# A change to a kernel

A Trainium2 kernel in Tile. Each change is traced through the code before it is run; then its result is given, and at the end why.

## The inputs

From the reference program:

~~~python
D_MODEL = 1024
BATCH = 1
SEQ = 256
DEPTH = 2
GLA_HEADS = 4
GLA_DK = 128
GLA_DV = 128
GLA_QK = GLA_HEADS * GLA_DK
GLA_V = GLA_HEADS * GLA_DV
GLA_GATE_RANK = 16
GLA_GATE_NORM = 16.0
GLA_CHUNK = 64
GMLP_GROUPS = 4
GMLP_GROUP_CH = 128
GMLP_WIDTH = GMLP_GROUPS * GMLP_GROUP_CH
GMLP_CHUNK = 128
MOBA_HEADS = 4
MOBA_HD = 128
MOBA_W = MOBA_HEADS * MOBA_HD
MOBA_BLOCK = 256
MOBA_TOPK = 3
MOBA_QBLOCK = 64
ROPE_THETA = 500000.0
ROPE_DIMS = MOBA_HD // 4
N_BRANCH = 3
BRANCH_W = 512
D_FF = 4 * D_MODEL
IN_COLS = 2 * GLA_QK + 2 * GLA_V + GLA_GATE_RANK + 2 * GMLP_WIDTH + 3 * MOBA_W + N_BRANCH * D_MODEL
DEEPNORM_ALPHA = (2 * DEPTH) ** 0.25
DEEPNORM_BETA = (8 * DEPTH) ** -0.25
LN_EPS = 1e-5
RMS_EPS = 1e-6
kernel_name = 'hybrid_gla_gmlp_moba_deepnorm'
_drawn_inputs = setup_inputs
def setup_inputs(seed: int = 0) -> dict:
    key = jax.random.key(seed)
    ks = jax.random.split(key, 20)
    L, D = DEPTH, D_MODEL
    nrm = lambda k, shape, s: jax.random.normal(k, shape, jnp.float32) * s
    offset = jax.random.randint(ks[1], (BATCH, 1), 0, 1024, dtype=jnp.int32)
    return {
        'x': nrm(ks[0], (BATCH, SEQ, D), 1.0),
        'positions': offset + jnp.arange(SEQ, dtype=jnp.int32)[None, :],
        'w_in': nrm(ks[2], (L, D, IN_COLS), D ** -0.5),
        'w_gate_up': nrm(ks[3], (L, GLA_GATE_RANK, GLA_QK), GLA_GATE_RANK ** -0.5),
        'b_gate': nrm(ks[4], (L, GLA_QK), 0.1),
        'gla_norm_w': 1.0 + nrm(ks[5], (L, GLA_DV), 0.02),
        'gmlp_ln_g': 1.0 + nrm(ks[6], (L, GMLP_WIDTH), 0.02),
        'gmlp_ln_b': nrm(ks[7], (L, GMLP_WIDTH), 0.02),
        'gmlp_w_s': nrm(ks[8], (L, GMLP_GROUPS, GMLP_CHUNK, GMLP_CHUNK), 0.5 * GMLP_CHUNK ** -0.5),
        'gmlp_b_s': 1.0 + nrm(ks[9], (L, GMLP_GROUPS, GMLP_CHUNK), 0.1),
        'w_branch': nrm(ks[10], (L, N_BRANCH, BRANCH_W, D), BRANCH_W ** -0.5),
        'w_out': nrm(ks[11], (L, D, D), DEEPNORM_BETA * D ** -0.5),
        'ln1_g': 1.0 + nrm(ks[12], (L, D), 0.02),
        'ln1_b': nrm(ks[13], (L, D), 0.02),
        'w_ff1': nrm(ks[14], (L, D, D_FF), D ** -0.5),
        'w_ff2': nrm(ks[15], (L, D_FF, D), DEEPNORM_BETA * D_FF ** -0.5),
        'ln2_g': 1.0 + nrm(ks[16], (L, D), 0.02),
        'ln2_b': nrm(ks[17], (L, D), 0.02),
    }
def setup_inputs(seed=0):
    import zlib
    import numpy as np
    out = dict(_drawn_inputs(seed))
    spreads = {}
    factors = {'w_gate_up': 3.166,
     'b_gate': 7.951,
     'gla_norm_w': 26.077,
     'gmlp_ln_g': 48.112,
     'gmlp_ln_b': 48.605,
     'gmlp_b_s': 3.113}
    for name, (base, spread) in spreads.items():
        noise = np.random.default_rng([zlib.crc32(name.encode()), seed]).standard_normal(out[name].shape)
        drawn = base * np.exp(spread * noise) if base else spread * noise
        out[name] = __import__('jax').numpy.asarray(drawn.astype(out[name].dtype))
    for name, factor in factors.items():
        out[name] = (out[name] * factor).astype(out[name].dtype)
    return out
~~~

## The kernel

This version passes the check below. Parts that the changes do not touch are left out, as marked.

~~~python
from contextlib import ExitStack
import numpy as np
import concourse.bass as bass
import concourse.tile as tile
from concourse import mybir
from concourse._compat import with_exitstack
F32 = mybir.dt.float32
F32R = mybir.dt.float32r
I32 = mybir.dt.int32
U8 = mybir.dt.uint8
AF = mybir.ActivationFunctionType
OP = mybir.AluOpType
AX = mybir.AxisListType
D = 1024
# ... lines 15 to 17 left out
NT = 2
H = 4
C_GQ, C_GK, C_GV, C_GG, C_LR, C_U, C_V, C_MQ, C_MK, C_MV, C_GL = (
    0, 512, 1024, 1536, 2048, 2064, 2576, 3088, 3600, 4112, 4624)
IN_COLS = 7696
ALPHA = (2 * L) ** 0.25
LN_EPS = 1e-5
RMS_EPS = 1e-6
SCALE = 128 ** -0.5
NEG = -3.0e38
# ... lines 28 to 34 stand in the diff
        self.first = self.last = None
class Unit:
    def __init__(self, pe, post, uses):
        self.pe, self.post, self.uses, self.start = pe, post, uses, None
@with_exitstack
def block_kernel(ctx, tc, ins, out):
    nc = tc.nc
    ctx.enter_context(tc.manual_schedule())
    sb = ctx.enter_context(tc.tile_pool(name="sb", bufs=1))
    psum = ctx.enter_context(tc.tile_pool(name="psum", bufs=1, space=bass.MemoryType.PSUM))
    def sbt(tag, width, name, bufs=1, dt=F32):
        return sb.tile([128, width], dt, tag=tag, name=name, bufs=bufs)
    def pbank(tag, name):
        return psum.tile([128, 512], F32, tag=tag, name=name, bufs=4)
    def v3(t, n):
        return t.rearrange("p (a b) -> p a b", a=n)
    x_in = ins["x"][0]
    xres = [sbt(f"xr{t}", D, f"xr{t}") for t in range(NT)]
    def load_x(t):
        for h in range(2):
            sl = slice(h * 512, (h + 1) * 512)
            nc.sync.dma_start(xres[t][:, sl], x_in[t * 128:(t + 1) * 128, sl])
    load_x(0)
    pieces = []
    units = []
    def piece(src, a, n):
        p = Piece(src, (a, n))
# ... lines 62 to 97 stand in the diff
        nc.gpsimd.memset(moba_mask[:, 128:256], 1)
        yield
        for h in range(H):
            nc.vector.tensor_scalar(gla_mask[:, h * 128:(h + 1) * 128], jp, 0.0, None, op0=OP.is_ge)
            nc.vector.memset(gla_mask[0:64, h * 128 + 64:(h + 1) * 128], 0)
        for c0 in (0, 256):
            nc.vector.tensor_scalar(moba_mask[:, c0:c0 + 128], jp, 0.0, None, op0=OP.is_le)
        yield
    def rope_tables():
        pos_i = sbt("PT", 384, "posi", bufs=2).bitcast(I32)[:32, :256]
        pos = ins["positions"]
        nc.sync.dma_start(pos_i, bass.AP(tensor=pos.tensor, offset=pos.offset, ap=[[0, 32], [1, 256]]))
        inv = sbt("inv", 1, "inv")
        nc.sync.dma_start(inv[:32], ins["rope_inv"])
        yield
        yield
        w = sbt("Rbl", 1024, "ropew")[:32].rearrange("p (a b) -> p a b", a=4)
        ang, kk, r = w[:, 0], w[:, 1], w[:, 2]
        nc.vector.tensor_copy(ang, pos_i)
        nc.vector.tensor_scalar(ang, ang, inv[:32], None, op0=OP.mult)
        TWO_PI = 2 * np.pi
        c1 = 6.28125
        rem = TWO_PI - c1
        c2 = float((np.array([rem], np.float32).view(np.uint32) & np.uint32(0xFFFFF000)).view(np.float32)[0])
        c3 = float(np.float32(rem - c2))
        magic = 12582912.0
        for tab, quarter in ((ctab, 0.25), (stab, 0.0)):
            nc.vector.tensor_scalar(kk, ang, float(np.float32(1.0 / TWO_PI)), quarter, op0=OP.mult, op1=OP.add)
            nc.vector.tensor_scalar(kk, kk, magic, None, op0=OP.add)
            nc.vector.tensor_scalar(kk, kk, magic, None, op0=OP.subtract)
            nc.vector.scalar_tensor_tensor(r, kk, -c1, ang, op0=OP.mult, op1=OP.add)
            nc.vector.scalar_tensor_tensor(r, kk, -c2, r, op0=OP.mult, op1=OP.add)
            nc.vector.scalar_tensor_tensor(r, kk, -c3, r, op0=OP.mult, op1=OP.add)
            if quarter:
                nc.vector.tensor_scalar(r, r, float(np.float32(np.pi / 2)), None, op0=OP.add)
            lim = 3.1415925
            nc.vector.tensor_scalar(r, r, lim, -lim, op0=OP.min, op1=OP.max)
            nc.scalar.activation(tab, r, AF.Sin)
            yield
        nc.vector.tensor_scalar(stab[0:16], stab[0:16], -1.0, None, op0=OP.mult)
# ... lines 138 to 140 left out
    def transpose_split(src, dst_hi, dst_lo, t, half):
        p = pbank("pw", "pT")
        for k in range(4):
            nc.tensor.transpose(p[:, k * 128:(k + 1) * 128], src[:, (half * 4 + k) * 128:(half * 4 + k + 1) * 128], ident)
        sl = (slice(None), slice(half * 4, half * 4 + 4), slice(t * 128, (t + 1) * 128))
        nc.scalar.copy(dst_hi[sl], v3(p, 4))
        nc.vector.tensor_tensor(dst_lo[sl], v3(p, 4), dst_hi[sl].bitcast(F32), op=OP.subtract)
    def residual_norm(t, acc, lnp, dst, final=False):
        g, b = lnp
        xr = xres[t]
        st = sbt("st", 12, "st", bufs=2)
        mv = sbt("mv", 3, "mvar", bufs=2)
        for h in range(2):
            sl = slice(h * 512, (h + 1) * 512)
# ... lines 155 to 160 left out
        for h in range(2):
            sl = slice(h * 512, (h + 1) * 512)
            nc.vector.scalar_tensor_tensor(xr[:, sl], xr[:, sl], mv[:, 0:1], g[:, sl], op0=OP.subtract, op1=OP.mult)
        for h in range(2):
            sl = slice(h * 512, (h + 1) * 512)
# ... lines 166 to 173 left out
        hi, lo = dst()
        for h in range(2):
            transpose_split(xr, hi, lo, t, h)
    def acc_w(o, p, x, cs, k0, start, stop):
        hi, lo = x
        n = p.shape[0]
        for i in range(n):
            k = k0 + i
            tr = [(p.hi[:, i, cs], hi[:, k, :]), (p.hi[:, i, cs], lo[:, k, :]), (p.lo[:, i, cs], hi[:, k, :])]
            for j, (w, a) in enumerate(tr):
                nc.tensor.matmul(o, w, a, start=start and i == 0 and j == 0, stop=stop and i == n - 1 and j == 2)
    def acc_s(o, b, i, x, k, t, cs, start, stop):
        hi, lo = x
        ts = slice(t * 128, (t + 1) * 128)
        tr = [(hi[:, k, ts], b.hi[:, i, cs]), (hi[:, k, ts], b.lo[:, i, cs]), (lo[:, k, ts], b.hi[:, i, cs])]
        for j, (a, w) in enumerate(tr):
            nc.tensor.matmul(o, a, w, start=start and j == 0, stop=stop and j == 2)
# ... lines 191 to 200 left out
    def build_layer(l, xT):
        w_in = ins["w_in"][l].rearrange("(k p) c -> p k c", p=128)
        st = {}
        def params_a():
            lng = sbt("Rke", 1024, "lng")
            for i, nm in enumerate(("gmlp_ln_g", "gmlp_ln_b")):
                a = ins[nm][l]
                nc.sync.dma_start(lng[:, i * 512:(i + 1) * 512],
                                    bass.AP(tensor=a.tensor, offset=a.offset, ap=[[0, 128], [1, 512]]))
            ws = sbt("RkT", 1024, "ws")
# ... lines 211 to 223 stand in the diff
                a = ins[f"ln{which}_{nm}"][l]
                t = sbt(tag, 1024, f"ln{nm}")
                nc.sync.dma_start(t, bass.AP(tensor=a.tensor, offset=a.offset, ap=[[0, 128], [1, 1024]]))
                r.append(t)
            return r
        def gmlp_v_post(t):
# ... lines 230 to 232 left out
            yield
            for _ in range(2 if t else 6):
                yield
            s6 = sbt("st", 12, "st", bufs=2)
            mv = sbt("mv", 3, "mvar", bufs=2)
            nc.vector.bn_stats(s6[:, 0:6], vs)
            nc.vector.bn_aggr(mv[:, 0:2], s6[:, 0:6])
            rstd_of(mv[:, 2:3], mv[:, 1:2], LN_EPS)
            nc.vector.scalar_tensor_tensor(vs, vs, mv[:, 0:1], st["lng"][:, 0:512], op0=OP.subtract, op1=OP.mult)
            yield
            nc.vector.scalar_tensor_tensor(vs, vs, mv[:, 2:3], st["lng"][:, 512:], op0=OP.mult, op1=OP.add)
        def gmlp_ws():
# ... lines 245 to 255 stand in the diff
            tmp = {}
# ... lines 257 to 263 stand in the diff
                                     start=True, stop=True)
                tmp[t] = sbt("Rz" if t else "Rt", 1024, "vs")[:, :512]
                nc.vector.tensor_tensor(tmp[t], p, st["ws"][:, 512:], op=OP.add)
                yield
            for t in range(NT):
                ts = slice(t * 128, (t + 1) * 128)
                y = v3(tmp[t], 4)
                nc.vector.tensor_tensor(y, y, u[:, :, ts], op=OP.mult)
                nc.scalar.copy(bh[:, :, ts], y)
# ... lines 273 to 280 stand in the diff
            for i in range(2):
# ... lines 282 to 288 stand in the diff
                    nc.scalar.activation(e[:, h], pj, AF.Abs, bias=st["bg"][:, h:h + 1])
                    nc.vector.tensor_scalar(m[:, h], pj, st["bg"][:, h:h + 1], 0.0, op0=OP.add, op1=OP.min)
            yield
            ef, mf = e.rearrange("p a b -> p (a b)"), m.rearrange("p a b -> p (a b)")
            nc.scalar.activation(ef, ef, AF.Exp, scale=-1.0)
            nc.scalar.activation(ef, ef, AF.Ln, bias=1.0)
            yield
            nc.vector.tensor_tensor(mf, mf, ef, op=OP.subtract)
            bc = v3(sbt("Rke", 1024, "bcum"), 4)
            for h in range(H):
# ... lines 299 to 304 stand in the diff
            bc = st["bc"].rearrange("p a b -> p (a b)")
            q, k, v = st["gq"], st["gk"], st["gv"]
            e1 = sbt("Rt", 1024, "ep")
            nc.scalar.activation(e1, bc, AF.Exp, scale=1.0 / 16.0)
            yield
            nc.vector.scalar_tensor_tensor(q, q, SCALE, e1, op0=OP.mult, op1=OP.mult)
# ... lines 311 to 314 left out
            nc.vector.tensor_tensor(ke.rearrange("p (a b) -> p a b", b=64), b64[:, :, 63:64].to_broadcast([128, 16, 64]),
                                    b64, op=OP.subtract)
            yield
            nc.scalar.activation(ke, ke, AF.Exp, scale=1.0 / 16.0)
            nc.scalar.activation(bc, bc, AF.Exp, scale=-1.0 / 16.0)
            yield
            nc.vector.tensor_tensor(ke, ke, k, op=OP.mult)
# ... lines 322 to 333 left out
            q3, k3 = v3(q, 4), v3(k, 4)
            for t in range(NT):
                p = pbank("ps", "pat")
                ts = slice(t * 128, (t + 1) * 128)
# ... lines 338 to 340 left out
            yield
            sts = sbt("RS", 1536, "states")
            v4 = v.rearrange("p (t h d) -> p t h d", t=2, h=4)
            for n in range(3):
                t, rows = n // 2, slice((n % 2) * 64, (n % 2) * 64 + 64)
                p = pbank("ps", "pkv")
                for h in range(H):
                    nc.tensor.matmul(p[:, h * 128:(h + 1) * 128], kT4[rows, t, h, :], v4[rows, t, h, :], start=True, stop=True)
                cur = sts[:, n * 512:(n + 1) * 512]
                if n == 0:
                    nc.scalar.copy(cur, p)
                else:
                    for h in range(H):
                        sl = slice(h * 128, (h + 1) * 128)
                        nc.vector.scalar_tensor_tensor(cur[:, sl], sts[:, (n - 1) * 512 + h * 128:(n - 1) * 512 + (h + 1) * 128],
                                                       dec[:, h * 4 + n:h * 4 + n + 1], p[:, sl], op0=OP.mult, op1=OP.add)
# ... lines 357 to 401 stand in the diff
            x = st[nm].rearrange("p (a b) -> p a b", a=4)[:32]
            w = sbt("Rbl", 1024, "ropet")[:32]
            w3 = v3(w, 4)
            nc.vector.stream_shuffle(w, st[nm][:32], [(i + 16) % 32 for i in range(32)])
            nc.vector.tensor_tensor(w3, w3, stab[:, None, :].to_broadcast([32, 4, 256]), op=OP.mult)
            yield
            nc.vector.tensor_tensor(x, x, ctab[:, None, :].to_broadcast([32, 4, 256]), op=OP.mult)
            nc.vector.tensor_tensor(x, x, w3, op=OP.add)
            yield
        def moba_main():
            q3, k3 = v3(st["mq"], 4), v3(st["mk"], 4)
            v4 = st["mv"].rearrange("p (t h d) -> p t h d", t=2, h=4)
            hd = [dict() for _ in range(H)]
            def scores(h):
                p = pbank("ps", "psc")
                nc.tensor.matmul(p[:, 0:128], q3[:, h, 0:128], k3[:, h, 0:128], start=True, stop=True)
                nc.tensor.matmul(p[:, 128:384], q3[:, h, 128:256], k3[:, h, :], start=True, stop=True)
# ... lines 419 to 426 left out
            def expo(h):
                s, m = hd[h]["s"], hd[h]["m"]
                for t, sl in enumerate((slice(0, 128), slice(128, 384))):
                    nc.scalar.activation(s[:, sl], s[:, sl], AF.Exp, bias=m[:, 2 + t:3 + t], scale=SCALE,
                                         accum_out=m[:, 4 + t:5 + t])
# ... lines 432 to 442 left out
            def pv(h):
                pt = hd[h]["pt"]
                if h == 0:
                    assert "gla_done" in st
                    st["c"] = (v3(sbt("Rgv", 1024, "ch").bitcast(F32R), 4), v3(sbt("RkT", 1024, "cl").bitcast(F32R), 4))
                ch, cl = st["c"]
                p = pbank("ps", "ppv")
                nc.tensor.matmul(p[:, 0:128], v4[:, 0, h, :], pt[:, 0:128], start=True, stop=True)
                nc.tensor.matmul(p[:, 128:256], v4[:, 0, h, :], pt[:, 128:256], start=True, stop=False)
                nc.tensor.matmul(p[:, 128:256], v4[:, 1, h, :], pt[:, 256:384], start=False, stop=True)
                nc.scalar.copy(ch[:, h], p[:, 0:256])
                nc.vector.tensor_tensor(cl[:, h], p[:, 0:256], ch[:, h].bitcast(F32), op=OP.subtract)
            for i in range(H + 3):
                for f, d in ((pv, 3), (trans, 2), (scores, 0), (expo, 1)):
                    if 0 <= i - d < H:
                        f(i - d)
                if i - 1 == H - 1:
                    st["exps_done"] = True
                yield
                if i < H:
                    yield
# ... lines 464 to 474 stand in the diff
                        def pe(t=t, nm=nm, bb=bb, kh=kh):
                            if kh == 0:
                                st["ps_" + nm, t] = pbank("ps", "pS" + nm)
                            for k in range(kh * 4, kh * 4 + 4):
                                acc_s(st["ps_" + nm, t], bb[k // 2], k % 2, xT(), k, t, slice(0, 512), k == 0, k == 7)
                        add_unit(bb[kh * 2:kh * 2 + 2], pe, (lambda t=t, fin=fin: fin(t)) if kh else None)
        def fin_v(t):
# ... lines 482 to 485 left out
            side.append(g)
        def fin_copy(nm, tag):
            def fin(t):
                if t == 0:
                    st[nm] = sbt(tag, 1024, nm)
                nc.scalar.copy(st[nm][:, t * 512:(t + 1) * 512], st["ps_" + nm, t])
            return fin
        st["fin_v"] = fin_v
        st["fin_gv"] = fin_copy("gv", "Rgv")
        st["fin_mv"] = fin_copy("mv", "Rbh")
        def w_units(c0, ntile, post):
            for j in range(ntile // 2):
                bb = w_pieces(w_in, c0 + j * 256, 256)
                for kh in range(2):
                    def pe(b=bb[kh], j=j, kh=kh):
                        for i in range(2):
                            m = 2 * j + i
                            if kh == 0:
                                st["pw", c0, m] = pbank("pw", "pW")
                            acc_w(st["pw", c0, m][:, :256], b, xT(), slice(i * 128, (i + 1) * 128), kh * 4, kh == 0, kh == 1)
                    def po(j=j):
                        for i in range(2):
# ... lines 508 to 514 stand in the diff
                side.append(gmlp_ws())
            nc.scalar.activation(v3(st["u"], 4)[:, m], p, AF.Gelu)
# ... lines 517 to 529 stand in the diff
                    st["G"] = v3(sbt("G", 6144, "gates"), 24)
                G = st["G"]
                i = br * 8 + m
                if br == 1:
                    nc.scalar.activation(G[:, i], p, AF.Sigmoid)
                    return
                if "sig_from" not in st:
                    if st.get("exps_done"):
                        raw = sorted(st["raw"])
                        for a in raw:
                            nc.scalar.activation(G[:, a], G[:, a], AF.Sigmoid)
                        st["sig_from"] = True
                    else:
                        st.setdefault("raw", []).append(i)
                        nc.scalar.copy(G[:, i], p)
                        return
                nc.scalar.activation(G[:, i], p, AF.Sigmoid)
            return post
        w_units(C_GL + 1024, 8, post_gl(1))
        def branch_units(br, key, post):
            wb = ins["w_branch"][l][br].rearrange("(k p) c -> p k c", p=128)
            for j in range(4):
                b = w_pieces(wb, j * 256, 256, 4)[0]
                def pe(b=b, j=j):
                    for i in range(2):
                        st["pb", br, 2 * j + i] = pbank("pw", "pB")
                        acc_w(st["pb", br, 2 * j + i][:, :256], b, st[key], slice(i * 128, (i + 1) * 128), 0, True, True)
                def po(j=j):
                    for i in range(2):
                        post(2 * j + i, st["pb", br, 2 * j + i][:, :256])
                add_unit([b], pe, po)
        def post_bb(m, p):
# ... lines 562 to 573 stand in the diff
                    st[nm] = sbt(tag, 1024, nm)
                nc.scalar.copy(v3(st[nm], 4)[:, m], p)
# ... lines 576 to 581 stand in the diff
        w_units(C_MK, 4, post_copy("mk", "Rv", lambda: rope("mk")))
        s_units(["mv"], [C_MV])
        first_gl = len(units)
        w_units(C_GL, 8, post_gl(0))
        units[first_gl].start = lambda: side.append(moba_main())
        w_units(C_GL + 2048, 8, post_gl(2))
        def post_ba(m, p):
            G = st["G"]
            g = G[:, m]
            nc.vector.tensor_tensor(g, p, g, op=OP.mult)
            nc.gpsimd.tensor_tensor(G[:, 8 + m], G[:, 8 + m], g, op=OP.add)
        branch_units(0, "a", post_ba)
        mT = new_xT("X", 4096)
        def post_bc(m, p):
            G = st["G"]
            g = G[:, 16 + m]
            hi, lo = mT()
# ... lines 599 to 609 left out
        def out_units(bl, acc_of, x_of, start0, fin, j0=0):
# ... lines 611 to 615 left out
            def unit(t, js, hfs, post=None):
                def pe():
                    for j in js:
                        for hf in hfs:
                            mm(t, j, hf)
                add_unit([bl[j] for j in js], pe, post)
# ... lines 622 to 634 left out
        def fin_of(which, dst, final=False):
            def fin(t, hf):
                if hf == 0:
                    st["fin", t] = residual_norm(t, st["acc", which, t], st[f"ln{which}"], dst, final)
                next(st["fin", t])
                if hf == 1:
                    side.append(st["fin", t])
# ... lines 642 to 647 left out
        units[first_out].start = ln1_load
        wf1 = ins["w_ff1"][l].rearrange("(k p) c -> p k c", p=128)
        wf2 = ins["w_ff2"][l].rearrange("(k p) c -> p k c", p=128)
# ... lines 651 to 653 left out
        def new_h(j):
            t = sbt(htags[j % 5], 1024, "h").bitcast(F32R)
            st["h", j] = (v3(t[:, :512], 2), v3(t[:, 512:], 2))
        fb = [w_pieces(wf1, j * 256, 256) for j in range(NS)]
        for t in range(NT):
            for j in range(NS):
                def pe(j=j, t=t):
                    p = st["pf", j, t] = pbank("pw", "pF")
                    for k in range(8):
# ... lines 663 to 669 stand in the diff
                        yield
                        if t == 0:
                            new_h(j)
                        hi, lo = st["h", j]
                        p = pbank("pw", "pFT")
                        for i in range(2):
                            nc.tensor.transpose(p[:, i * 128:(i + 1) * 128], r[:, i * 128:(i + 1) * 128], ident)
                        ts = slice(t * 128, (t + 1) * 128)
                        pv = v3(p[:, :256], 2)
                        nc.scalar.copy(hi[:, :, ts], pv)
                        nc.vector.tensor_tensor(lo[:, :, ts], pv, hi[:, :, ts].bitcast(F32), op=OP.subtract)
                    g = tr()
                    next(g)
                    side.append(g)
                add_unit(fb[j], pe, post)
        def ff1_units(j):
            bb = w_pieces(wf1, j * 256, 256)
            for kh in range(2):
                def pe(b=bb[kh], kh=kh):
                    for i in range(2):
                        if kh == 0:
                            st["pf", j, i] = pbank("pw", "pF")
                        acc_w(st["pf", j, i][:, :256], b, x1T(), slice(i * 128, (i + 1) * 128), kh * 4, kh == 0, kh == 1)
                def post():
# ... lines 694 to 700 stand in the diff
                        nc.vector.tensor_tensor(lo[:, i], r, hi[:, i].bitcast(F32), op=OP.subtract)
                add_unit([bb[kh]], pe, post if kh else None)
        def ff2_units(j):
            bb = [piece(wf2[:, 2 * j + i:2 * j + i + 1, :], 1, 1024) for i in range(2)]
            for i in range(2):
                def pe(i=i):
                    for t in range(NT):
                        acc = acc_of(2)(t)
                        for hf in range(2):
                            acc_s(acc[hf], bb[i], 0, st["h", j], i, t, slice(hf * 512, (hf + 1) * 512), j == 0 and i == 0, False)
                add_unit([bb[i]], pe)
        first_ff = len(units)
# ... lines 713 to 717 left out
        units[first_ff].start = ln2_load
        xN = new_xT("X", 4096)
        b2 = [piece(wf2[:, k:k + 1, :], 1, 1024) for k in range(2 * (NF - NS), 2 * NF)]
        first_b2 = len(units)
        out_units(b2, acc_of(2), lambda j: (st["h", NF - NS + j // 2], j % 2), False, fin_of(2, xN, l == L - 1))
# ... lines 723 to 740 stand in the diff
            if p.first is None:
                p.first = i
            p.last = i
    assert all(a.first <= b.first for a, b in zip(pieces, pieces[1:]))
    hi_at, lo_at = {}, {}
# ... lines 746 to 752 stand in the diff
        prev = s
        hi_at.setdefault(max(s, -1), []).append(p)
        lo_at.setdefault(max(min(s + 1, p.first), s, -1), []).append(p)
    loaded = [0]
    def load_upto(n):
        while loaded[0] < min(n, len(pieces)):
            start_load(pieces[loaded[0]])
            loaded[0] += 1
    taken = [0]
    rank = {id(p): n for n, p in enumerate(pieces)}
    def take_lo():
        split_lo(pieces[taken[0]])
        taken[0] += 1
        load_upto(taken[0] + RAW_BUFS)
    def splits(i):
        for p in hi_at.get(i, []):
            while taken[0] <= rank[id(p)] - RAW_BUFS:
# ... lines 770 to 772 left out
            while taken[0] <= rank[id(p)]:
                take_lo()
    def advance():
        for g in list(side):
            try:
# ... lines 778 to 789 stand in the diff
        advance()
        splits(i)
        u.pe()
        if u.post:
            u.post()
    while side:
        advance()
_INS = ['x', 'positions', 'w_in', 'w_gate_up', 'b_gate', 'gla_norm_w', 'gmlp_ln_g', 'gmlp_ln_b', 'gmlp_w_s', 'gmlp_b_s',
# ... lines 798 to 816 left out
~~~

## The check

Each version is built for the chip and then run in the instruction-level simulator with its race detector on. The run must end, and the outputs must be finite and agree with the reference within bounds. A version can fail by a data race, a semaphore race, a deadlock, NaN or inf, wrong values, a read of memory that it has not written, or a refusal by the build. The simulator fills memory that was never written with NaN and refuses most reads of bytes that still belong to an earlier tile. Tile gives a tile its slot at its first write; tiles of one tag take their slots in the order in which the code first writes them, while other ready work may be reordered; a deadlock over slots is found when the kernel is built. The race detector takes semaphore waits and drains, with what follows from them, as order. Queue order serves between TensorE's matmuls and transposes, except in the row-tile case below; on another engine it does not order a compute instruction's write after an earlier compute instruction's read, whatever the distance. It also counts as data races, when nothing orders them, two engines on one PSUM bank and 32-partition quadrant, reads included; two matmuls from different row tiles of one tiling mode into one bank and quadrant; and two Pool instructions in which different Q7 cores both read or both write the same 16 partitions, the cores being counted from each operand's start partition. A wait on an engine's compute instruction covers its earlier compute instructions. Most reads of SBUF or PSUM bytes last written under another tensor's name are refused, padding included.

## Change 1, to the kernel above

~~~diff
--- before.py
+++ after.py
@@ -28,7 +28,7 @@
 RAW_BUFS = 4
 SPLIT_BUFS = 9
 LEAD = 7
-WARM = 8
+WARM = 10
 class Piece:
     def __init__(self, src, shape):
         self.src, self.shape = src, shape
@@ -62,36 +62,43 @@
         pieces.append(p)
         return p
     def start_load(p):
-        p.raw = v3(sbt("wraw", 1024, "wraw", bufs=RAW_BUFS), p.shape[0])
+        n = p.shape[0] * p.shape[1]
+        p.raw = v3(sbt("wraw", 1024, "wraw", bufs=RAW_BUFS)[:, :n], p.shape[0])
         nc.sync.dma_start(p.raw, p.src)
     def split_hi(p):
-        p.hi = v3(sb.tile([128, 1024], F32R, tag="whi", name="whi", bufs=SPLIT_BUFS), p.shape[0])
+        n = p.shape[0] * p.shape[1]
+        p.hi = v3(sb.tile([128, 1024], F32R, tag="whi", name="whi", bufs=SPLIT_BUFS)[:, :n], p.shape[0])
         nc.scalar.copy(p.hi, p.raw)
     def split_lo(p):
-        p.lo = v3(sb.tile([128, 1024], F32R, tag="wlo", name="wlo", bufs=SPLIT_BUFS), p.shape[0])
+        n = p.shape[0] * p.shape[1]
+        p.lo = v3(sb.tile([128, 1024], F32R, tag="wlo", name="wlo", bufs=SPLIT_BUFS)[:, :n], p.shape[0])
         nc.vector.tensor_tensor(p.lo, p.raw, p.hi.bitcast(F32), op=OP.subtract)
     def add_unit(uses, pe, post=None):
         units.append(Unit(pe, post, uses))
     side = []
     jp = sb.tile([128, 128], I32, tag="jp", name="jp")
     nc.gpsimd.iota(jp, pattern=[[1, 128]], base=0, channel_multiplier=-1)
+    wtile = sbt("PT", 384, "warmt", bufs=2)[:, :128]
+    nc.vector.memset(wtile, 0.0)
+    warm = psum.tile([128, 512], F32, tag="pw", name="warm", bufs=4)
+    for _ in range(WARM):
+        nc.tensor.matmul(warm[:, :128], wtile, wtile, start=True, stop=True)
     ident = sbt("ident", 128, "ident")
     nc.vector.tensor_scalar(ident, jp, 0.0, None, op0=OP.is_equal)
     tril_t = sbt("trilt", 128, "trilt")
     nc.vector.tensor_scalar(tril_t, jp, 0.0, None, op0=OP.is_ge)
-    warm = psum.tile([128, 512], F32, tag="pw", name="warm", bufs=4)
-    for _ in range(WARM):
-        nc.tensor.matmul(warm[:, :128], ident, ident, start=True, stop=True)
     half_c = sbt("halfc", 1, "halfc")
     nc.gpsimd.memset(half_c, -0.5)
-    mean_c = sbt("meanc", 1, "meanc")
-    nc.gpsimd.memset(mean_c, 1.0 / 128.0)
+    wgx = sb.tile([80, 512], F32R, tag="wgx", name="wgx")
+    lrx = sb.tile([80, 256], F32R, tag="lrx", name="lrx")
     gla_mask = sb.tile([128, 512], U8, tag="glam", name="glam")
     moba_mask = sb.tile([128, 384], U8, tag="mobam", name="mobam")
     scan_mask = sbt("scanm", 256, "scanm")
     ctab = sb.tile([32, 256], F32, tag="ctab", name="ctab")
     stab = sb.tile([32, 256], F32, tag="stab", name="stab")
     def late_consts():
+        nc.gpsimd.memset(wgx.bitcast(F32), 0.0)
+        nc.gpsimd.memset(lrx.bitcast(F32), 0.0)
         nc.gpsimd.memset(scan_mask, 1.0)
         for n in range(4):
             nc.gpsimd.memset(scan_mask[:, n * 64:n * 64 + 1], 0.0)
@@ -211,13 +218,16 @@
             nc.sync.dma_start(v3(ws[:, :512], 4), ins["gmlp_w_s"][l].rearrange("g t s -> t g s"))
             a = ins["gmlp_b_s"][l]
             nc.sync.dma_start(ws[:, 512:], bass.AP(tensor=a.tensor, offset=a.offset, ap=[[0, 128], [1, 512]]))
-            wg = sb.tile([16, 512], F32, tag="wg", name="wg")
-            nc.sync.dma_start(wg, ins["w_gate_up"][l])
+            rs = sbt("RS", 1536, "wst")
+            wst, wg, st["wgtmp"] = rs[:, :512], rs[:, 512:1024], rs[:, 1024:]
+            for r in (0, 32, 64):
+                nc.sync.dma_start(wg[r:r + 16], ins["w_gate_up"][l])
             bg = sbt("bg", 4, "bg")
             nc.sync.dma_start(bg, ins["b_gate"][l].rearrange("(h p) -> p h", p=128))
-            nw = sbt("nw", 1, "nw")
-            nc.sync.dma_start(nw, ins["gla_norm_w"][l].rearrange("(p o) -> p o", o=1))
-            st.update(lng=lng, ws=ws, wg=wg, bg=bg, nw=nw)
+            nw = sbt("nw", 128, "nw")
+            a = ins["gla_norm_w"][l]
+            nc.sync.dma_start(nw, bass.AP(tensor=a.tensor, offset=a.offset, ap=[[0, 128], [1, 128]]))
+            st.update(lng=lng, ws=ws, wst=wst, wgraw=wg, bg=bg, nw=nw)
         def params_ln(which):
             r = []
             for nm, tag in (("g", "Rt"), ("b", "Rz")):
@@ -245,11 +255,11 @@
             p = pbank("pw", "pws")
             for g in range(4):
                 nc.tensor.transpose(p[:, g * 128:(g + 1) * 128], st["ws"][:, g * 128:(g + 1) * 128], ident)
-            wst = sbt("RS", 1536, "wst")
+            wst = st["wst"]
             for g in range(4):
                 sl = slice(g * 128, (g + 1) * 128)
                 nc.vector.tensor_tensor(wst[:, sl], p[:, sl], tril_t, op=OP.mult)
-            st["wst"] = wst
+            st["wst_done"] = True
             yield
         def gmlp_main():
             u, v, wst = v3(st["u"], 4), st["v"], st["wst"]
@@ -257,7 +267,7 @@
             bh, bl = v3(sbt("Rbh", 1024, "bh").bitcast(F32R), 4), v3(sbt("Rbl", 1024, "bl").bitcast(F32R), 4)
             st["b"] = (bh, bl)
             for t in range(NT):
-                p = pbank("ps", "pvs")
+                p = pbank("pw", "pvs")
                 for g in range(4):
                     sl = slice(g * 128, (g + 1) * 128)
                     nc.tensor.matmul(p[:, sl], v[:, t * 512 + g * 128:t * 512 + (g + 1) * 128], wst[:, sl],
@@ -273,8 +283,8 @@
                 nc.vector.tensor_tensor(bl[:, :, ts], y, bh[:, :, ts].bitcast(F32), op=OP.subtract)
                 yield
         def gla_gate():
-            lr = sbt("PT", 384, "lr", bufs=2)[:16, :256]
-            nc.scalar.copy(lr, st["ps_lr"][:16, :256])
+            for _ in range(2 if l else 5):
+                yield
             nc.scalar.preload_act_table_set("natural_log_exp_and_others")
             yield
             e, m = v3(sbt("Rt", 1024, "gla_e"), 4), v3(sbt("Rz", 1024, "gla_z"), 4)
@@ -282,7 +292,7 @@
                 p = pbank("ps", "pg")
                 for j in range(2):
                     h = 2 * i + j
-                    nc.tensor.matmul(p[:, j * 256:(j + 1) * 256], st["wg"][:, h * 128:(h + 1) * 128], lr, start=True, stop=True)
+                    nc.tensor.matmul(p[:, j * 256:(j + 1) * 256], wgx[:, h * 128:(h + 1) * 128], lrx, start=True, stop=True)
                 for j in range(2):
                     h = 2 * i + j
                     pj = p[:, j * 256:(j + 1) * 256]
@@ -299,6 +309,7 @@
                 nc.vector.tensor_tensor_scan(bc[:, h], scan_mask, m[:, h], 0.0, op0=OP.mult, op1=OP.add)
             st["bc"] = bc
             yield
+        st["gla_gate"] = gla_gate
         def gla_main():
             while "bc" not in st:
                 yield
@@ -357,45 +368,46 @@
                 yield
             o, sq = sbt("Rz", 1024, "o"), sbt("Rt", 1024, "osq")
             at4 = at.rearrange("p (t h d) -> p t h d", t=2, h=4)
-            for i in range(2):
+            rs = sbt("rs", 8, "rs")
+            for t in range(NT):
                 p = pbank("ps", "po")
-                for j in range(2):
-                    h = 2 * i + j
-                    for t in range(NT):
-                        c0 = j * 256 + t * 128
-                        nc.tensor.matmul(p[:, c0:c0 + 128], v4[:, t, h, :], at4[:, t, h, :], start=True, stop=False)
-                        for n in range(2 * t, 2 * t + 2):
-                            if n == 0:
-                                continue
-                            off = j * 256 + n * 64
-                            nc.tensor.matmul(p[:, off:off + 64], sts[:, (n - 1) * 512 + h * 128:(n - 1) * 512 + (h + 1) * 128],
-                                             q3[:, h, n * 64:(n + 1) * 64], start=False, stop=n == 2 * t + 1)
-                sl = slice(i * 512, (i + 1) * 512)
-                nc.scalar.copy(o[:, sl], p)
-                nc.scalar.activation(sq[:, sl], p, AF.Square)
-                yield
-            p = pbank("ps", "pms")
-            for h in range(H):
-                for t in range(NT):
-                    i = h * 2 + t
-                    nc.tensor.matmul(p[:, i:i + 1], sq[:, h * 256 + t * 128:h * 256 + (t + 1) * 128], mean_c, start=True, stop=True)
-            rs = sbt("rs", 8, "rs")
-            nc.vector.tensor_scalar(rs, p[:, 0:8], RMS_EPS, None, op0=OP.add)
+                for h in range(H):
+                    c = slice(h * 128, (h + 1) * 128)
+                    first = t == 0
+                    for n in range(max(2 * t, 1), 2 * t + 2):
+                        r = slice((n % 2) * 64, (n % 2) * 64 + 64)
+                        nc.tensor.matmul(p[r, c], q3[:, h, n * 64:(n + 1) * 64],
+                                         sts[:, (n - 1) * 512 + h * 128:(n - 1) * 512 + (h + 1) * 128],
+                                         start=True, stop=False)
+                    for r in (slice(64, 128), slice(0, 64)) if first else (slice(0, 128),):
+                        nc.tensor.matmul(p[r, c], at4[:, t, h, r], v4[:, t, h, :],
+                                         start=first and r.start == 0, stop=True)
+                nc.scalar.copy(o[:, t * 512:(t + 1) * 512], p)
+                yield
+                for h in range(H):
+                    c = slice(t * 512 + h * 128, t * 512 + (h + 1) * 128)
+                    nc.scalar.activation(sq[:, c], o[:, c], AF.Square, accum_out=rs[:, t * 4 + h:t * 4 + h + 1])
+            nc.vector.tensor_scalar(rs, rs, 1.0 / 128.0, RMS_EPS, op0=OP.mult, op1=OP.add)
             nc.gpsimd.tensor_tensor(rs, rs, half_c.to_broadcast([128, 8]), op=OP.pow)
             yield
             yield
-            for i in range(2):
-                p = pbank("ps", "prs")
-                for j in range(4):
-                    nc.tensor.transpose(p[:, j * 128:(j + 1) * 128], rs[:, i * 4 + j:i * 4 + j + 1].to_broadcast([128, 128]), ident)
-                sl = slice(i * 512, (i + 1) * 512)
-                nc.vector.scalar_tensor_tensor(o[:, sl], o[:, sl], st["nw"], p, op0=OP.mult, op1=OP.mult)
-            yield
-            nc.vector.tensor_tensor(o, o, st["gg"], op=OP.mult)
+            for i in range(8):
+                c = slice(i * 128, (i + 1) * 128)
+                nc.vector.scalar_tensor_tensor(o[:, c], o[:, c], rs[:, i:i + 1], st["gg"][:, c], op0=OP.mult, op1=OP.mult)
+                if i == 3:
+                    yield
+            yield
             ah, al = sbt("Rq", 1024, "ah").bitcast(F32R), sbt("Rk", 1024, "al").bitcast(F32R)
-            nc.scalar.copy(ah, o)
-            nc.vector.tensor_tensor(al, o, ah.bitcast(F32), op=OP.subtract)
             st["a"] = (v3(ah, 4), v3(al, 4))
+            for t in range(NT):
+                p = pbank("ps", "poT")
+                for h in range(H):
+                    c = slice(h * 128, (h + 1) * 128)
+                    nc.tensor.transpose(p[:, c], o[:, t * 512 + h * 128:t * 512 + (h + 1) * 128], ident)
+                ts = slice(t * 128, (t + 1) * 128)
+                nc.scalar.copy(st["a"][0][:, :, ts], v3(p, 4))
+                nc.vector.tensor_tensor(st["a"][1][:, :, ts], v3(p, 4), st["a"][0][:, :, ts].bitcast(F32), op=OP.subtract)
+                yield
             st["gla_done"] = True
             yield
         def rope(nm):
@@ -464,11 +476,40 @@
         def w_pieces(w, c0, c, kt=8, step=4):
             return [piece(w[:, k:k + step, c0:c0 + c], step, c) for k in range(0, kt, step)]
         st["params"] = params_a
+        def first_units():
+            sizes = [1, 1, 1, 1, 2, 2]
+            bb, k0 = [], 0
+            for a in sizes:
+                bb.append((k0, piece(w_in[:, k0:k0 + a, C_V:C_V + 512], a, 512)))
+                k0 += a
+            k0 = 0
+            gv = []
+            for a in (2, 2, 2, 2):
+                gv.append((k0, piece(w_in[:, k0:k0 + a, C_GV:C_GV + 512], a, 512)))
+                k0 += a
+            def unit(nm, part, t):
+                fin = st["fin_" + nm]
+                def pe():
+                    for k, p in part:
+                        if k == 0:
+                            st["ps_" + nm, t] = pbank("ps", "pS" + nm)
+                        for i in range(p.shape[0]):
+                            acc_s(st["ps_" + nm, t], p, i, xT(), k + i, t, slice(0, 512), k + i == 0, k + i == 7)
+                last = part[-1][0] + part[-1][1].shape[0] == 8
+                add_unit([p for _, p in part], pe, (lambda: fin(t)) if last else None)
+            for part in (bb[0:2], bb[2:4]):
+                unit("v", part, 0)
+            for part in (bb[0:2], bb[2:4]):
+                unit("v", part, 1)
+            for p in bb[4:]:
+                for t in range(NT):
+                    unit("v", [p], t)
+            for p in gv:
+                for t in range(NT):
+                    unit("gv", [p], t)
         def s_units(names, cols):
             bl = [w_pieces(w_in, c, 512, 8, 2) for c in cols]
             seq = [(t, i, kh) for t in range(NT) for i in range(len(names)) for kh in range(2)]
-            if l == 0:
-                seq.sort(key=lambda s: (s[1], s[2], s[0]))
             for t, i, kh in seq:
                         nm, bb = names[i], bl[i]
                         fin = st["fin_" + nm]
@@ -508,7 +549,10 @@
                             m = 2 * j + i
                             post(m, st["pw", c0, m][:, :256])
                     add_unit([bb[kh]], pe, po if kh else None)
-        s_units(["v", "gv"], [C_V, C_GV])
+        if l == 0:
+            first_units()
+        else:
+            s_units(["v", "gv"], [C_V, C_GV])
         def post_u(m, p):
             if m == 0:
                 st["u"] = sbt("Ru", 1024, "u")
@@ -517,13 +561,49 @@
             if m == 3:
                 side.append(gmlp_main())
         w_units(C_U, 4, post_u)
-        def post_gg(m, p):
-            if m == 0:
+        def gg_units():
+            def start():
                 st["gg"] = sbt("Rgg", 1024, "gg")
-            g = v3(st["gg"], 4)[:, m]
-            nc.scalar.activation(g, p, AF.Sigmoid)
-            nc.vector.tensor_tensor(g, p, g, op=OP.mult)
-        w_units(C_GG, 4, post_gg)
+                st["pgg"] = [[pbank("ps", "pGG") for _ in range(2)] for _ in range(NT)]
+            for k in range(8):
+                p = piece(w_in[:, k:k + 1, C_GG:C_GG + 528], 1, 528)
+                def pe(k=k, p=p):
+                    if k == 0:
+                        start()
+                    for t in range(NT):
+                        for j in range(2):
+                            acc_s(st["pgg"][t][j][:, :264], p, 0, xT(), k, t, slice(j * 264, j * 264 + 264), k == 0, k == 7)
+                add_unit([p], pe, post_gg if k == 7 else None)
+        def post_gg():
+            lrs = sbt("lrs", 32, "lrs")
+            for t in range(NT):
+                for j, n in ((0, 264), (1, 248)):
+                    g = st["gg"][:, t * 512 + j * 264:t * 512 + j * 264 + n]
+                    p = st["pgg"][t][j]
+                    nc.scalar.activation(g, p[:, :n], AF.Sigmoid)
+                    nc.vector.tensor_tensor(g, p[:, :n], g, op=OP.mult)
+                nc.vector.tensor_copy(lrs[:, t * 16:(t + 1) * 16], st["pgg"][t][1][:, 248:264])
+            st["lrs"] = lrs
+            def weigh():
+                yield
+                g8 = v3(st["gg"], 8)
+                nc.gpsimd.tensor_tensor(g8, g8, st["nw"][:, None, :].to_broadcast([128, 8, 128]), op=OP.mult)
+                yield
+                raw = st["wgraw"]
+                tmp = st["wgtmp"].bitcast(F32R)
+                nc.scalar.copy(wgx[0:16], raw[0:16])
+                nc.scalar.copy(wgx[32:48], raw[32:48])
+                nc.scalar.copy(tmp[64:80], raw[64:80])
+                yield
+                nc.vector.tensor_tensor(wgx[64:80], raw[64:80], tmp[64:80].bitcast(F32), op=OP.subtract)
+                p = pbank("pw", "plr")
+                for t in range(NT):
+                    nc.tensor.transpose(p[:16, t * 128:(t + 1) * 128], lrs[:, t * 16:(t + 1) * 16], ident)
+                nc.scalar.copy(lrx[0:16], p[:16, :256])
+                nc.scalar.copy(lrx[64:80], p[:16, :256])
+                nc.vector.tensor_tensor(lrx[32:48], p[:16, :256], lrx[0:16].bitcast(F32), op=OP.subtract)
+            side.append(weigh())
+        gg_units()
         def post_gl(br):
             def post(m, p):
                 if "G" not in st:
@@ -562,12 +642,6 @@
             g = st["G"][:, 8 + m]
             nc.vector.tensor_tensor(g, p, g, op=OP.mult)
         branch_units(1, "b", post_bb)
-        blr = piece(w_in[:, :, C_LR:C_LR + 128], 8, 128)
-        def pe_lr():
-            st["ps_lr"] = pbank("pw", "pLR")
-            acc_w(st["ps_lr"][:, :256], blr, xT(), slice(0, 128), 0, True, True)
-        st["lr_unit"] = len(units)
-        add_unit([blr], pe_lr, lambda: side.append(gla_gate()))
         def post_copy(nm, tag, then=None):
             def post(m, p):
                 if m == 0:
@@ -576,6 +650,7 @@
                 if m == 3 and then:
                     side.append(then())
             return post
+        st["gk_unit"] = len(units)
         w_units(C_GK, 4, post_copy("gk", "Rk"))
         w_units(C_GQ, 4, post_copy("gq", "Rq", gla_main))
         w_units(C_MQ, 4, post_copy("mq", "Ru", lambda: rope("mq")))
@@ -663,7 +738,7 @@
                         acc_s(p[:, :256], fb[j][k // 4], k % 4, x1T(), k, t, slice(0, 256), k == 0, k == 7)
                 def post(j=j, t=t):
                     def tr():
-                        r = sbt("fr", 256, "fr", bufs=3)
+                        r = sbt("SP" if j % 2 else "PT", 384, "fr", bufs=2)[:, :256]
                         nc.scalar.activation(r, st["pf", j, t][:, :256], AF.Relu)
                         nc.scalar.activation(r, r, AF.Square)
                         yield
@@ -694,7 +769,7 @@
                     new_h(j)
                     hi, lo = st["h", j]
                     for i in range(2):
-                        r = sbt("fr", 256, "fr", bufs=3)
+                        r = sbt("SP" if j % 2 else "PT", 384, "fr", bufs=2)[:, :256]
                         nc.scalar.activation(r, st["pf", j, i][:, :256], AF.Relu)
                         nc.scalar.activation(hi[:, i], r, AF.Square)
                         nc.vector.tensor_tensor(r, r, r, op=OP.mult)
@@ -723,18 +798,18 @@
         st["late_unit"] = first_b2
         return xN, st
     x0T = new_xT("X", 4096)
-    def initial(t):
+    def initial(t, h):
         hi, lo = x0T()
-        for h in range(2):
-            transpose_split(xres[t], hi, lo, t, h)
+        transpose_split(xres[t], hi, lo, t, h)
     xT = x0T
     sts = []
     for l in range(L):
         xT, s = build_layer(l, xT)
         sts.append(s)
-    units[2].start = sts[0]["params"]
-    units[6].start = lambda: side.append(late_consts())
-    units[sts[0]["lr_unit"]].start = lambda: side.append(rope_tables())
+    units[4].start = sts[0]["params"]
+    units[8].start = lambda: side.append(late_consts())
+    units[sts[0]["gk_unit"]].start = lambda: (side.append(rope_tables()), side.append(sts[0]["gla_gate"]()))
+    units[sts[1]["gk_unit"]].start = lambda: side.append(sts[1]["gla_gate"]())
     units[sts[0]["late_unit"]].start = sts[1]["params"]
     for i, u in enumerate(units):
         for p in u.uses:
@@ -746,7 +821,7 @@
     prev, count, extra = -LEAD, 0, 0
     for n, p in enumerate(pieces):
         free = max(q.last for q in pieces[:n - SPLIT_BUFS + 1]) + 1 if n >= SPLIT_BUFS else -LEAD
-        s = max(prev + 1, free, p.first - LEAD)
+        s = max(prev + 1, free, p.first - (LEAD if n > 8 else 3))
         if count < 2 and max(prev, free) == prev and (p.first - s < 3 or p.first - s < LEAD - 1 and prev >= extra + 2):
             s = extra = prev
         count = count + 1 if s == prev else 1
@@ -778,12 +853,12 @@
                 next(g)
             except StopIteration:
                 side.remove(g)
-    load_upto(2)
+    load_upto(RAW_BUFS)
     load_x(1)
-    load_upto(RAW_BUFS)
-    initial(0)
+    initial(0, 0)
     splits(-1)
-    units[1].start = lambda: initial(1)
+    units[1].start = lambda: (initial(0, 1), initial(1, 0))
+    units[2].start = lambda: initial(1, 1)
     for i, u in enumerate(units):
         if u.start:
             u.start()
~~~

### Trace

1. Hunks in order.
- `WARM` becomes 10.
- `start_load`, `split_hi` and `split_lo` slice tiles to `n` columns.
- Warm matmuls read `wtile` (tag PT) and write a "pw" bank. `mean_c` goes; `wgx` and `lrx` (80 partitions, F32R) come and are zeroed in `late_consts`.
- `params_a` puts `wst`, three copies of `wg` and a scratch area in one RS tile; `nw` becomes [128,128].
- `gmlp_main` uses "pw"; `gla_gate` runs later and contracts over 80 rows.
- The `gla_main` output is token-major, with rms sums by `accum_out` and transposes into `a`.
- `first_units` replaces `s_units` for layer 0's v and gv; `gg_units`, `post_gg` and `weigh` replace `w_units(C_GG)` and the lr unit.
- `fr` moves to tags SP and PT. `initial`, unit starts and the lead rule change.

2. Warm-up. `nc.vector.memset(wtile, 0.0)` writes all 128 columns that the matmul reads, under that name. `warm` is never read. PT has two slots, and the next writer is `pos_i`, long after. Closed.

3. Does each early unit find its transposed x? With sizes [1,1,1,1,2,2] the starts are k = 0,1,2,3,4,6.
- Units 0 and 1 read t=0, k 0..3: `initial(0, 0)`.
- Units 2 and 3 read t=1, k 0..3: `initial(1, 0)` at unit 1.
- Unit 4 reads t=0, k 4,5: `initial(0, 1)` at unit 1. Unit 5 reads t=1: `initial(1, 1)` at unit 2.
- Units 6 and 7 end at 6+2=8, so `fin_v` is called; gv takes units 8..15.

Every read follows its writer. Four "ps" banks serve v and gv.

4. Split schedule, by hand. n=0: s=-3. n=1: candidate -2, 0-(-2)=2<3, so -3. n=2: -2. n=3: -2. n=4: 1 (first 4). n=5: 3. n=6: 5. n=7: 7. n=8: 9. n=9 (first 14): free is 3, candidate 10, lowered to 9. All are at or before first use. Pieces 0..3 split at -1, filling the four raw slots; piece 4 is loaded after `take_lo`. Piece 9 reuses piece 0's split slot, last used by unit 2. Firsts run 0,0,1,1,4,6,8..., so the order assertion holds.

5. Can `gg_units` deadlock on "ps"? `start` takes four "ps" banks and holds them over units 20..27. A side generator asking "ps" there would put a PE instruction ahead of the matmuls that free them. Layer 0's generators appended by then are late constants, v posts, `gmlp_ws` ("pw") and `gmlp_main`, whose `pvs` is now "pw". `gla_gate` and `gla_main` start after `gk_unit`. Layer 1 has the same order. The move to "pw" is what closes this. Each accumulator has its own bank, start at k=0 and stop at k=7.

6. Column split: 264+264=528=512+16. `pgg[t][1][:, 248:264]` holds exactly the lr columns (2048..2063). gg writes t*512..+264 and then 248 more, filling the [token, 512] layout that `o` now has.

7. `wgx` and `lrx`. Rows 0:16 hi·hi, 32:48 hi·lo, 64:80 lo·hi; rows between are zeroed at unit 8, before `weigh` around unit 28. DMAs fill raw rows 0, 32 and 64, and `tmp[64:80]` is written before it is read. The subtract takes both SBUF inputs from partition 64, so the Trainium skill's VectorE warning about two SBUF inputs in different quadrants does not apply. `lrx[32:48]` has one PSUM and one SBUF input, both at partition 0. K=80 covers initialised rows only. Whether the builder objects to zeros stored through an F32 view of an F32R tile is not shown; the Trainium skill does not say.

8. New output matmuls and the written-bits. The Trainium skill's PSUM page says a first matmul clears bits over the bank in the quadrants written, and later ones add where set.
- t=0: n=1 only, `p[64:128, c]` start=True; then rows 64:128 start=False, adding; then rows 0:64 start=True, clearing only quadrants 0 and 1.
- t=1: n=2 starts rows 0:64, n=3 starts rows 64:128, then one 128-row matmul with start=False adds to both.
- The next h clears bits, not data, and the previous h's columns are complete.

K is 128 throughout, so there are no different row tiles. Operands are swapped consistently: at[key, query] against v[key, d], and q[dk, query] against state[dk, dv].

9. Norm. `rs` column t*4+h is written by all eight `accum_out`s before the `tensor_scalar`; column i pairs with o at i*128=t*512+h*128. gg was multiplied by nw on Pool, every operand starting at partition 0, so core shares agree. Transposes give a[dv, h, tokens], the layout the branch used. `ah` reuses Rq after the last read of q; `al` reuses Rk.

10. Does `assert "gla_done" in st` still hold? Count from `gk_unit`=0.
- gk takes 0..3 and gq 4..7, so `gla_main` first runs at 8. `gla_gate` in layer 0 idles 0..4, preloads at 5, and sets `bc` at 8, ahead of `gla_main` in the list.
- Printed yields put the states at 12..14, the two `po` steps at 15 and 16, rs at 17, scaling at 19 and 20, transposes at 21 and 22, and done at 23, plus any hidden yields.
- `moba_main` starts at 20 and reaches `pv(0)` on its seventh step, at 26; `gla_main` is earlier in the list.

The margin is three hidden yields in lines 311–314, 322–333 and 338–340. The deciding lines are left out.

11. Timing of tables: `rope_tables` uses steps 0..4 and Rbl, whose branch readers precede `gk_unit`. `gla_gate` preloads its set at step 5, after Sin.

12. `fr` in SP and PT: r is written at the post and transposed on the second advance after it, so few are live against two slots each. Space: `fr` frees 3072 bytes and `wg` 2048; `wgx`, `lrx`, `nw` and `lrs` add under 4 KiB. It shrinks.

13. Weighing: no printed line leaves an unwritten read, a slot cycle or a cleared partial sum. The riskiest new access is the column-split accumulation in `po`, closed by `start=first and r.start == 0` and the per-quadrant clearing. Residual doubt rests on the hidden yields before `gla_done` and the zeroed F32R tiles. The forecast is a pass.

Verdict before the run: it passes the check (chance of passing: 77 in 100).

### Result

The version passed the check.

## Why change 1 passed

A near version deadlocked:

~~~text
DeadlockException: Deadlock detected!
Tile pvs_550 (needed by I-551, InstMatmult from kernel.py::273) is waiting for a slot of tag 'ps' of pool 'psum' (bufs=4); all of that tag's slots are held by pGG_534, pGG_535, pGG_536, pGG_537.
Tile wraw_561 (needed by I-562, InstDMACopy from kernel.py::67) is waiting for a slot of tag 'wraw' (without tag= or offset=, a tile's tag is its name) of pool 'sb' (bufs=4); all of that tag's slots are held by wraw_416, wraw_458, wraw_490, wraw_531.
If the tiles on a line above must be live at the same time, raise bufs= for their tag or give some of them another tag.
  line 884, in kernel: with tile.TileContext(nc) as tc:
~~~

From that version to this one:

~~~diff
--- before.py
+++ after.py
@@ -268,5 +268,5 @@
             st["b"] = (bh, bl)
             for t in range(NT):
-                p = pbank("ps", "pvs")
+                p = pbank("pw", "pvs")
                 for g in range(4):
                     sl = slice(g * 128, (g + 1) * 128)
@@ -374,9 +374,13 @@
                 for h in range(H):
                     c = slice(h * 128, (h + 1) * 128)
-                    nc.tensor.matmul(p[:, c], at4[:, t, h, :], v4[:, t, h, :], start=True, stop=False)
+                    first = t == 0
                     for n in range(max(2 * t, 1), 2 * t + 2):
-                        nc.tensor.matmul(p[(n % 2) * 64:(n % 2) * 64 + 64, c], q3[:, h, n * 64:(n + 1) * 64],
+                        r = slice((n % 2) * 64, (n % 2) * 64 + 64)
+                        nc.tensor.matmul(p[r, c], q3[:, h, n * 64:(n + 1) * 64],
                                          sts[:, (n - 1) * 512 + h * 128:(n - 1) * 512 + (h + 1) * 128],
-                                         start=False, stop=n == 2 * t + 1)
+                                         start=True, stop=False)
+                    for r in (slice(64, 128), slice(0, 64)) if first else (slice(0, 128),):
+                        nc.tensor.matmul(p[r, c], at4[:, t, h, r], v4[:, t, h, :],
+                                         start=first and r.start == 0, stop=True)
                 nc.scalar.copy(o[:, t * 512:(t + 1) * 512], p)
                 yield
~~~

The place most likely to break was the "ps" tag, which has four slots. `start` in `gg_units` takes all four as `st["pgg"]` and holds them over eight units, from k=0 until `post_gg` reads them after k=7. Any other "ps" tile first written on the tensor queue in that span waits for a slot that only later matmuls on the same queue can free.

`gmlp_main`, appended by `post_u` at m == 3, takes its first step in the `advance()` just before k=0, and its second, which writes the t=1 `pvs` tile, inside that span. The line `p = pbank("pw", "pvs")` keeps its two tiles out of "ps".

The near version had `p = pbank("ps", "pvs")`. Its message names `pvs_550` as waiting on 'ps', with all slots held by `pGG_534` to `pGG_537`. The waiting `wraw_561` is likely a consequence.

The second changed place is the `po` accumulation. Each 64-row group opens with `start=True`, and by the PSUM page of the Trainium skill that clears written-bits only in the quadrants written, so at t=1 the 128-row matmul with `start=False` adds in both halves. The near version opened with a 128-row matmul and then used `start=False`, which the same page also allows. Its run stopped at the build, so that ordering was not run.

The trace in hindsight. Step 5 decided it: it named `pvs` against the four held "ps" banks and the move to "pw", and the near version's message confirms that mechanism. Step 8 covers the other changed hunk.

Step 4 is false in two values: "n=5: 3" and "n=7: 7" miss the second clause of the lowering rule, `p.first - s < LEAD - 1 and prev >= extra + 2`. At n=5 it reads 3 < 6 and 1 >= 0, so s is 1; at n=7 it reads 3 < 6 and 5 >= 3, so s is 5. Both are still before first use, so the conclusion of that step stands.

The space sum of step 12 holds: `wgx`, `lrx`, `nw` and `lrs` take 2048, 1024, 512 and 128 bytes per partition, 3712 in all, against 3072 + 2048 = 5120 freed.

Step 10 rested on left-out lines (hidden yields before `gla_done`), and step 7 left open the zeros stored through `wgx.bitcast(F32)`. The pass settles both for the build and simulator; neither is shown on a chip.

To carry over. When accumulators are made to hold every slot of a PSUM tag across several units, list each side generator that can run in that span and check that none first writes a tile of that tag.
